# A change to a kernel

A Trainium2 kernel in Tile. Each change is traced through the code before it is run; then its result is given, and at the end why.

## The inputs

From the reference program:

~~~python
D_MODEL = 1024
BATCH = 1
SEQ = 128
DEPTH = 2
DEC_BATCH = 1
DEC_SEQ = 512
PAST_LEN = 128
GRID_W = 64
N_AB = (DEPTH + 1) // 2
N_C = DEPTH // 2
MLA_HEADS = 8
QK_NOPE_DIM = 64
QK_ROPE_DIM = 32
V_HEAD_DIM = 64
Q_LORA_RANK = 384
KV_LORA_RANK = 256
ROPE_BASE = 10000.0
ROPE_AXIS_DIM = QK_ROPE_DIM // 2
Q_BLOCK = 128
ATTN_SCALE = (QK_NOPE_DIM + QK_ROPE_DIM) ** -0.5
GMLP_GROUPS = 8
GMLP_CHUNK = 128
GMLP_WIDTH = D_MODEL // 2
GMLP_GROUP_DIM = GMLP_WIDTH // GMLP_GROUPS
QA_END = Q_LORA_RANK
KVA_END = QA_END + KV_LORA_RANK
KPE_END = KVA_END + QK_ROPE_DIM
IN_AB = KPE_END + 2 * GMLP_WIDTH
MIX_AB = MLA_HEADS * V_HEAD_DIM + GMLP_WIDTH
POOL_WINDOWS = (2, 4, 8, 16)
POOL_GROUP_DIM = D_MODEL // len(POOL_WINDOWS)
D_FF = 4 * D_MODEL
N_MOD = 6
EPS = 1e-6
kernel_name = 'hybrid_mla_gmlp_pool_diffusion_step'
_first_inputs = setup_inputs
_narrow_inputs = setup_inputs
~~~

The reference program's inputs, by name, type and shape:

~~~text
x_prompt: float32 [1, 128, 1024]
x_sample: float32 [1, 512, 1024]
cache_ckv: float32 [1, 1, 128, 256]
cache_kpe: float32 [1, 1, 128, 32]
c: float32 [1, 1024]
c_ctx: float32 [1024]
w_mod: float32 [2, 1024, 6144]
b_mod: float32 [2, 6144]
norm1_g: float32 [2, 1024]
norm2_g: float32 [2, 1024]
w_in_ab: float32 [1, 1024, 1696]
q_a_g: float32 [1, 384]
kv_a_g: float32 [1, 256]
w_q_b: float32 [1, 384, 768]
w_kv_b: float32 [1, 256, 1024]
gmlp_v_g: float32 [1, 512]
w_spatial: float32 [1, 8, 128, 128]
b_spatial: float32 [1, 8, 128]
w_out_ab: float32 [1, 1024, 1024]
w_pool: float32 [1, 4, 256, 256]
pool_scale: float32 [1, 1024]
w_ff1: float32 [2, 1024, 4096]
w_ff2: float32 [2, 4096, 1024]
final_g: float32 [1024]
~~~

## The kernel

This version passes the check below. Parts that the changes do not touch are left out, as marked.

~~~python
from contextlib import ExitStack
import numpy as np
import concourse.bass as bass
import concourse.tile as tile
from concourse import mybir
from concourse._compat import with_exitstack
from concourse.masks import make_identity
F32 = mybir.dt.float32
F32R = mybir.dt.float32r
AF = mybir.ActivationFunctionType
ALU = mybir.AluOpType
AX = mybir.AxisListType
PSUM = bass.MemoryType.PSUM
DRAM = bass.MemoryType.DRAM
D = 1024
KD = D // 128
NS, NP = 512, 128
T = NS + NP
NT = T // 128
NH = 8
NOPE, ROPE, VD = 64, 32, 64
# ... lines 22 to 28 left out
EPS = 1e-6
SCALE = float((NOPE + ROPE) ** -0.5)
PAD = 8
HW = 340
RAWB = 5
POOL_AT = 5
# ... lines 35 to 40 stand in the diff
def segs(c):
    out = []
    if c[0] < NS:
        out.append((c[0], min(c[1], NS), 0))
    if c[1] > NS:
        out.append((max(c[0], NS), c[1], 1))
# ... lines 47 to 50 left out
class Background:
    def __init__(self):
        self.q = []
    def add(self, g):
        self.q.append(g)
    def step(self, n=1):
        while n > 0 and self.q:
# ... lines 58 to 61 left out
            except StopIteration:
                self.q.pop(0)
# ... lines 64 to 66 left out
class Weights:
    def __init__(self, nc, raw):
        self.nc, self.raw = nc, raw
        self.items, self.loaded, self.done = [], 0, 0
        self.raw_live, self.raw_cap, self.tiles, self.live, self.cap = 0, RAWB, {}, 0, 0
        self.raws = {}
        self.slots = None
        self.caps = {}
# ... lines 75 to 80 stand in the diff
    def loads(self):
        while self.loaded < len(self.items):
            key, loads, size, use = self.items[self.loaded]
            self.raw_cap = self.caps.get(key, self.raw_cap)
            if self.raw_live + len(loads) > self.raw_cap:
                return
            ts = []
            for src, shape in loads:
                t = self.raw.tile([128, 1024], F32, tag="raw", name="raw")
# ... lines 90 to 93 left out
                self.nc.sync.dma_start(out=v, in_=src)
                ts.append(t)
# ... lines 96 to 98 left out
    def pump(self, n=1):
        if self.skip:
            self.skip = False
            return
        while n > 0 and self.done < len(self.items):
            key, loads, size, use = self.items[self.done]
            own = self.own.get(key)
            if use is None and own is None and self.live >= self.cap or key == self.hold:
                return
            self.loads()
            if self.done not in self.raws:
                return
            ts = self.raws.pop(self.done)
            if use is None:
                if own is None:
                    w = self.slots.tile([128, 2, 1024], F32R, tag="w", name="w")
                    self.live += 1
                else:
# ... lines 117 to 123 stand in the diff
                rest = None
            else:
                rest = use(ts)
            self.done += 1
            for f in self.later:
                f[0] -= 1
            self.flush(0)
            if rest:
                self.skip = False
                d = self.done
                self.pump()
                rest()
                self.skip = self.done > d
            self.used(len(loads))
            n -= 1
# ... lines 139 to 146 left out
    def need(self, key):
        while key not in self.tiles:
            self.skip = False
            d = self.done
            self.pump(1)
            assert self.done > d, (key, self.items[self.done][0], self.live)
        return self.tiles[key]
    def free(self, key):
        del self.tiles[key]
        self.live -= key not in self.own
@with_exitstack
def body(ctx, tc, a):
    nc = tc.nc
    mm = nc.tensor.matmul
    act = nc.scalar.activation
    vec = nc.vector
    enter = ctx.enter_context
    enter(tc.manual_schedule())
    def pool(name, bufs, side=None, space=None):
        kw = {"reuse_waits": "tile"}
        if side:
            kw["side"] = side
        if space is not None:
            kw["space"] = space
        s = ExitStack()
        p = s.enter_context(tc.tile_pool(name=name, bufs=bufs, **kw))
        return p, s
    const, s_const = pool("const", 1)
    hp, s_hp = pool("hp", 16)
    xp, s_xp = pool("xp", 2)
    rawp, s_raw = pool("rawp", RAWB)
    sc, s_sc = pool("sc", 5)
    dr, s_dr = pool("dr", 1, space=DRAM)
    psa, s_psa = pool("psa", 1, space=PSUM)
    st = Weights(nc, rawp)
    bg = Background()
    def hl(hi, lo, src):
        act(out=hi, in_=src, func=AF.Copy)
        vec.tensor_tensor(out=lo, in0=src, in1=hi.bitcast(F32), op=ALU.subtract)
    NV = a["vecs"].shape[1]
    vecs = const.tile([128, NV], F32, name="vecs")
    cvec = const.tile([128, KD, 2], F32, name="cvec")
    nc.scalar.dma_start(out=cvec, in_=a["cvec"])
    nc.scalar.dma_start(out=vecs, in_=a["vecs"])
    ident = const.tile([128, 128], F32, name="ident")
    make_identity(nc, ident)
    ones = const.tile([128, 1], F32, name="ones")
    nc.gpsimd.memset(ones, 1.0)
    eps = const.tile([128, 1], F32, name="eps")
    nc.gpsimd.memset(eps, EPS)
# ... lines 197 to 205 left out
    sl = const.tile([128, KD, 2], F32, name="sl")
    act(out=sl, in_=cvec, func=AF.Exp, scale=-1.0)
    vec.tensor_scalar(out=sl, in0=sl, scalar1=1.0, scalar2=None, op0=ALU.add)
    vec.reciprocal(sl, sl)
    cs = const.tile([128, KD, 32], F32, name="cs")
    nc.gpsimd.memset(cs, 0.0)
    vec.tensor_tensor(out=cs[:, :, 0:2], in0=cvec, in1=sl, op=ALU.mult)
    modc = {}
    mod_ps = {}
    def mod_use(l, g, k):
        def use(ts):
            if k == 0:
                mod_ps[l, g] = psa.tile([128, 512], F32, tag="mod", name="mod_ps")
            ps = mod_ps[l, g]
            for j in range(4):
                mm(
# ... lines 222 to 226 left out
                    tile_position=(0, 32 * j),
# ... lines 228 to 231 left out
    def mod_end(l, g):
        ps = mod_ps.pop((l, g))
        row = sc.tile([128, 512], F32, tag="modrow", name="modrow", bufs=1)
        vec.tensor_copy(row, ps)
        pt = psa.tile([128, 4, 4, 32], F32, tag="mod", name="mod_pt")
        for i in range(4):
            nc.tensor.transpose(
                pt[:, i, :, :].rearrange("p j c -> p (j c)"), row[:, i * 128:(i + 1) * 128], ident
            )
        m = const.tile([128, 4, 4, 2], F32, name=f"mod{l}{g}")
        b = V["b_mod", l][:, 16 * g:16 * g + 16].rearrange("p (j i) -> p j i", j=4)
        for c in range(2):
            vec.tensor_tensor(
                out=m[:, :, :, c], in0=pt[:, :, :, c].rearrange("p i j -> p j i"), in1=b, op=ALU.add
# ... lines 246 to 249 left out
    def mod_done(l, j, m):
        modc[l, j] = m
        if j == 1 or j == 4:
            gain = V["n1" if j == 1 else "n2", l]
            s = const.tile([128, 8, 2], F32, name=f"s{l}{j}")
# ... lines 255 to 259 left out
        if l == 1 and j == 2:
            gp = const.tile([128, 8, 2], F32, name="gp")
            vec.tensor_tensor(
                out=gp, in0=m, in1=V["pool_scale"].unsqueeze(2).to_broadcast([128, 8, 2]), op=ALU.mult
            )
            vec.tensor_scalar(out=gp[:, 0:2], in0=gp[:, 0:2], scalar1=0.5, scalar2=None, op0=ALU.mult)
            modc[l, j, "p"] = gp
    sel = const.tile([128, 2], F32, name="sel")
    b1 = const.tile([128, KD], F32, name="b1")
    mod0_ps = psa.tile([128, 512], F32, tag="mod", name="mod0_ps")
    mod0_row = sc.tile([128, 512], F32, tag="modrow", name="mod0_row", bufs=1)
    sh0 = const.tile([128, KD, 2], F32, name="sh0")
    s0 = const.tile([128, KD, 2], F32, name="s0")
    modc[0, 0], modc[0, 1, "s"] = sh0, s0
    rows0 = {}
    def mod0_rows(ts, f):
        half = slice(256 * (f % 2), 256 * (f % 2) + 256)
        ps = mod0_ps[:, half]
        for h in range(2):
            for j in range(4):
                mm(
# ... lines 281 to 285 left out
                    tile_position=(0, 32 * j),
                )
        rows0[f] = mod0_row[:, half]
        vec.tensor_copy(rows0[f], ps)
    def mod0_cols(f, p):
        row = rows0.pop(f)
        for i in range(2):
            mm(p[:, 2 * i:2 * i + 2], lhsT=row[:, tok(i)], rhs=sel, start=True, stop=True)
# ... lines 294 to 300 left out
    def add_mod(l, g, ks=range(KD)):
        for k in ks:
            w = a["w_mod"][l, k * 128:(k + 1) * 128, :]
            st.add(
                ("mod", l, g, k),
# ... lines 306 to 311 left out
    def vmod_use(l, j, k):
        def use(ts):
            if k == 0:
                mod_ps[l, j] = [rawp.tile([128, 1024], F32, tag="raw", name=f"acc{c}") for c in range(2)]
            acc, raw = mod_ps[l, j], ts[0]
            w = [cs[:, k, c:c + 1] for c in range(2)]
            if k == 0:
                vec.tensor_scalar(out=acc[0], in0=raw, scalar1=w[0], scalar2=None, op0=ALU.mult)
            else:
                vec.scalar_tensor_tensor(out=acc[0], in0=raw, scalar=w[0], in1=acc[0], op0=ALU.mult, op1=ALU.add)
            if k == KD - 1:
                st.later += [[VM_LAG[0], lambda: vmod_sum(l, j)], [VM_LAG[1], lambda: vmod_end(l, j)]]
            def rest():
                act(out=raw if k else acc[1], in_=raw, func=AF.Copy, scale=w[1])
                if k:
                    nc.gpsimd.tensor_tensor(out=acc[1], in0=acc[1], in1=raw, op=ALU.add)
            return rest
        return use
    def vmod_sum(l, j):
        acc = mod_ps.pop((l, j))
        ps = psa.tile([128, 512], F32, tag="mod", name="mod_ps")
        for q in range(4):
            mm(
                ps[32 * q:32 * q + 32, :], lhsT=one, rhs=acc[q % 2][:, 512 * (q // 2):512 * (q // 2) + 512],
                start=True, stop=True, tile_position=(0, 32 * q),
            )
        row = sc.tile([128, 512], F32, tag="modrow", name="modrow", bufs=1)
        vec.tensor_copy(row, ps)
        mod_ps[l, j] = row
    def vmod_end(l, j):
        row = mod_ps.pop((l, j))
        pt = psa.tile([128, 4, 4, 32], F32, tag="mod", name="vmod_pt")
        for i in range(4):
            nc.tensor.transpose(pt[:, i, :, :].rearrange("p q n -> p (q n)"), row[:, tok(i)], ident)
        m = const.tile([128, 8, 2], F32, name=f"mod{l}{j}")
        for h in range(2):
            b = V["b_mod", l][:, 8 * j + 4 * h:8 * j + 4 * h + 4]
            vec.tensor_tensor(
                out=m[:, 4 * h:4 * h + 4, :], in0=pt[:, :, 2 * h:2 * h + 2, 0],
# ... lines 351 to 353 left out
    def vmods(l):
        for j in range(6):
            for k in range(KD):
                w = a["w_mod"][l, k * 128:(k + 1) * 128, j * 1024:(j + 1) * 1024]
                yield ("mod", l, j, k), [(w, (1024,))], 0, vmod_use(l, j, k)
            yield None
    def tok(t):
        return slice(t * 128, (t + 1) * 128)
    def rows(w, k0, nk, c0, n):
        return w[k0 * 128:(k0 + nk) * 128, c0:c0 + n].rearrange("(k p) n -> p k n", p=128)
# ... lines 364 to 373 left out
    for nm, c0 in (("v", 1184), ("u", 672)):
        for k in range(0, KD, 2):
            st.add((nm, k), [(rows(w_in, k, 2, c0, GW), (2, GW))], 1024)
    for k in range(3):
        st.add(("wq", k), [(a["w_qx"][k * 128:(k + 1) * 128, :], (1024,))], 1024)
    st.add(("ws",), [(a["w_sp"], (1024,))], 1024)
    for k in range(2):
        st.add(("wkv", k), [(a["w_kvx"][k * 128:(k + 1) * 128, :], (1024,))], 1024)
    add_mod(0, 1)
    add_mod(0, 2)
    st.hold = ("mod", 0, 1, 0)
# ... lines 385 to 399 left out
    for l in range(2):
        add_w1(l, 0)
        vm = vmods(1)
        for b in range(1, NFB + 1):
            n0 = len(st.items)
# ... lines 405 to 407 left out
            if l == 0:
                ws, st.items[n0:] = st.items[n0:], []
                for i, w in enumerate(ws):
                    st.items.append(w)
                    v = next(vm, None) if VM_AT[0] <= 8 * b + i < VM_AT[1] else None
                    if v:
                        st.items.append(v)
                        st.caps.setdefault(v[0], RAWB - 2)
    def new_x():
        hs = [xp.tile([128, 4, T], F32, tag="X", name=f"x{i}") for i in range(2)]
        return [hs[k // 4][:, k % 4, :] for k in range(KD)], hs
    x, xh = new_x()
    psp, s_ps = pool("ps0", 6, space=PSUM)
    right0, s_r0 = pool("right0", 1, side="right")
    right, s_r1 = pool("right1", 1, side="right")
    act(out=mod0_row[:, 0:1], in_=eps, func=AF.Sqrt)
    ssx = const.tile([128, NT], F32, name="ssx")
    wkv_t = [right0.tile([128, 2, 1024], F32R, name=f"wkv{k}") for k in range(2)]
    tq = right.tile([128, 2, T], F32, name="tq")
    junk = tq.rearrange("p a t -> p (a t)")[:, 0:1024]
    xr = right.tile([128, KD, T], F32, tag="vn", name="xr")
    xts = xr.rearrange("p k t -> p (k t)").rearrange("p (t n) -> p t n", t=NT)
    for t in range(NT):
        xt = xts[:, t, :]
        nc.sync.dma_start(out=xt, in_=a["x"][tok(t), :])
        act(out=junk, in_=xt, func=AF.Square, accum_out=ssx[:, t:t + 1])
        for q in range(2):
            pt = psp.tile([128, 4, 128], F32, tag="z", name="xt_ps")
            for i in range(4):
                nc.tensor.transpose(pt[:, i, :], xt[:, tok(4 * q + i)], ident)
            vec.tensor_copy(xh[q][:, :, tok(t)], pt)
    st.loads()
    def rsqrt_cols(ss, n, dim, nm, scale=1.0):
        y, t, v = (sc.tile([128, 8], F32, tag="m", name=nm + i, bufs=10)[:, 0:n] for i in "ytv")
        vec.tensor_scalar(out=v, in0=ss, scalar1=1.0 / dim, scalar2=EPS, op0=ALU.mult, op1=ALU.add)
        act(out=y, in_=v, func=AF.Sqrt)
        vec.reciprocal(y, y)
        vec.tensor_tensor(out=t, in0=y, in1=v, op=ALU.mult)
        vec.scalar_tensor_tensor(out=t, in0=t, scalar=-0.5, in1=y, op0=ALU.mult, op1=ALU.mult)
        vec.scalar_tensor_tensor(out=y, in0=t, scalar=1.5, in1=y, op0=ALU.add, op1=ALU.mult)
        if scale != 1.0:
            vec.tensor_scalar(out=y, in0=y, scalar1=scale, scalar2=None, op0=ALU.mult)
        return y
    def subtiles(c):
        n = c[1] - c[0]
        out = [(o, 0) for o in range(0, n - 127, 128)]
        if n % 128:
            out.append((n - 128, 128 - n % 128))
        return out
    def spread(R, y, c):
        for j, (o, skip) in enumerate(subtiles(c)):
            mm(
# ... lines 460 to 462 left out
    class Norm:
        n_made = 0
        def __init__(self, x, c, eng=None):
# ... lines 466 to 469 left out
            self.seen, self.last = 0, []
            self.nm = f"nrm{Norm.n_made}"
            self.psum = lambda: psa.tile([128, 512], F32, tag="a", name="R_ps")
        def new(self, nm):
            return sc.tile([128, 332], F32, tag="n", name=nm)[:, 0:self.n]
        def square(self, k):
            if self.pairs is None:
                q = self.new("sq")
            else:
                if self.seen % 2 == 0:
                    self.pairs.append(new_hc("sq").bitcast(F32))
# ... lines 481 to 486 left out
            elif self.seen < KD - 1:
                self.wait.append(q)
                if self.eng is nc.gpsimd:
                    self.add()
            else:
                self.last.append(q)
# ... lines 493 to 496 left out
        def rest(self):
# ... lines 498 to 501 left out
            for j, (o, _) in enumerate(sub):
                for i, q in enumerate([self.acc] + self.last):
                    mm(cols[:, j:j + 1], lhsT=q[:, o:o + 128], rhs=ones, start=(i == 0), stop=(i == 2))
# ... lines 505 to 513 left out
    def norm_h(N, s, sh, H):
# ... lines 515 to 517 left out
        for k in range(KD + 1):
            if k < KD:
                t = N.new("ht")
                ts.append(t)
                H.append(new_hc(f"h{k}"))
                for c0, c1, m in segs(c):
                    v = slice(c0 - c[0], c1 - c[0])
                    vec.scalar_tensor_tensor(
                        out=t[:, v], in0=x[k][:, c0:c1], scalar=s[:, k, m:m + 1], in1=N.R[:, v],
# ... lines 527 to 529 left out
            if k:
                for c0, c1, m in segs(c):
                    v = slice(c0 - c[0], c1 - c[0])
                    vec.scalar_tensor_tensor(
                        out=H[k - 1][:, 1, v], in0=ts[k - 1][:, v], scalar=sh[:, k - 1, m:m + 1],
                        in1=H[k - 1][:, 0, v].bitcast(F32), op0=ALU.add, op1=ALU.subtract,
# ... lines 536 to 541 stand in the diff
    C0 = ((0, 332), (332, T))
    vec.tensor_reduce(
        out=sel, in_=ident.rearrange("p (j q) -> p q j", j=4)[:, 0:2, :], op=ALU.add, axis=AX.X
    )
    vec.tensor_scalar(out=b1, in0=V["b_mod", 0][:, 8:16], scalar1=1.0, scalar2=None, op0=ALU.add)
    rx = rsqrt_cols(ssx, NT, D, "rx")
    Rx = psa.tile([128, 512], F32, tag="a", name="Rx_ps")
    spread(Rx, rx, (0, NS))
    misc = psp.tile([128, 512], F32, tag="z", name="misc_ps")
    spread(misc[:, 0:NP], rx[:, 4:], (NS, T))
    H = [(new_h(f"hh{k}"), new_h(f"hl{k}")) for k in range(KD)]
    s, sh = modc[0, 1, "s"], modc[0, 0]
    def first_h(k):
        for c0, c1, m, R in ((0, NS, 0, Rx), (NS, T, 1, misc[:, 0:NP])):
            hi, lo = (t[:, c0:c1] for t in H[k])
            xv, b = xr[:, k, c0:c1], sh[:, k, m:m + 1]
            vec.scalar_tensor_tensor(
                out=xv, in0=x[k][:, c0:c1], scalar=s[:, k, m:m + 1], in1=R, op0=ALU.mult, op1=ALU.mult
            )
            act(out=hi, in_=xv, func=AF.Identity, bias=b)
# ... lines 562 to 564 left out
    def low(k, m):
        c0, c1 = (0, NS) if m == 0 else (NS, T)
        vec.scalar_tensor_tensor(
            out=H[k][1][:, c0:c1], in0=xr[:, k, c0:c1], scalar=sh[:, k, m:m + 1],
            in1=H[k][0][:, c0:c1].bitcast(F32), op0=ALU.add, op1=ALU.subtract,
        )
    def mm3(ps, st_, mv, first, last):
        mm(ps, lhsT=st_[0], rhs=mv[0], start=first, stop=False)
        mm(ps, lhsT=st_[0], rhs=mv[1], start=False, stop=False)
        mm(ps, lhsT=st_[1], rhs=mv[0], start=False, stop=last)
    def z_block(nm, items, n, pre=None):
        ps = [psp.tile([128, 512], F32, tag="z", name=f"{nm}_ps") for _ in range(NT)]
        for k0, nk in items:
            w = st.need((nm, k0))
            for k in range(k0, k0 + nk):
# ... lines 580 to 582 left out
                for t in range(NT):
                    mm3(
                        ps[t][:, 0:n],
                        (H[k][0][:, tok(t)], H[k][1][:, tok(t)]),
# ... lines 587 to 593 left out
            if k0 != items[-1][0]:
                st.pump(2)
        return ps
    gkv = right.tile([128, RKV], F32, name="gkv")
    kcs = right.tile([128, 2, NS // 128, ROPE], F32, name="kcs")
    kpe = right.tile([128, 6, ROPE], F32, name="kpe")
    ps_kv = [psp.tile([128, 512], F32, tag="z", name="kv_ps") for _ in range(NT)]
    def kv_step(k):
# ... lines 602 to 605 left out
        for t in range(NT):
            mm3(
                ps_kv[t][:, 0:n],
                (H[k][0][:, tok(t)], H[k][1][:, tok(t)]),
# ... lines 610 to 615 left out
    st.pump(2)
    for f in range(KD + KV_LAG):
        if f < KD:
            if f < KD - 1:
                while f + 1 not in rows0:
                    st.pump()
# ... lines 622 to 651 left out
        vec.tensor_tensor(out=rot[:, 0], in0=kpe[:, 1:5, :], in1=kcs[:, 0], op=ALU.mult)
# ... lines 653 to 657 left out
        vec.tensor_tensor(out=kpe[:, 1:5, :], in0=rot[:, 0], in1=rot[:, 1], op=ALU.add)
# ... lines 659 to 674 left out
    def ckv_post():
        for j in range(6):
# ... lines 677 to 679 left out
            hi = ckvT[0][:, :, tok(j)]
# ... lines 681 to 687 left out
    for k0 in range(0, KD, 2):
        w = st.need(("qa", k0))
        for k in (k0, k0 + 1):
            o = (k - k0) * RQ
            for m in range(3):
                for c in C0:
# ... lines 694 to 703 left out
        if k0 < KD - 2:
            st.pump(2)
    bg.drain()
    ug = [xp.tile([128, NT, GW], F32, tag="X", name=f"ug{i}") for i in range(2)]
    ssq = ug[0].rearrange("p t n -> p (t n)")[:, 0:T]
    qs = ug[1].rearrange("p t n -> p (t n)")[:, 0:3 * T].rearrange("p (m n) -> p m n", m=3)
    for m in range(3):
        for c in C0:
            dst, p = qs[:, m, c[0]:c[1]], ps_qa[m, c][:, 0:c[1] - c[0]]
            if c is C0[0]:
                act(out=dst, in_=p, func=AF.Copy)
            else:
                vec.tensor_copy(dst, p)
    def qa_post():
        for m in range(3):
            g = V["q_a_g"][:, m:m + 1]
            act(out=qaT[0][:, m, :], in_=qs[:, m, :], func=AF.Copy, scale=g)
# ... lines 721 to 725 left out
            vec.scalar_tensor_tensor(
                out=qaT[1][:, m, :], in0=qs[:, m, :], scalar=g, in1=qaT[0][:, m, :].bitcast(F32),
                op0=ALU.mult, op1=ALU.subtract,
# ... lines 729 to 731 left out
        p = psa.tile([128, 512], F32, tag="a", name="ssq_ps")
        for t in range(NT):
            mm(p[:, t:t + 1], lhsT=ssq[:, tok(t)], rhs=ones, start=True, stop=True)
        rq = rsqrt_cols(p[:, 0:NT], NT, RQ, "rq", SCALE)
        yield "stop"
        for c, j0 in (((0, NS), 0), ((NS, T), 4)):
            R = psa.tile([128, 512], F32, tag="a", name="Rq_ps")[:, 0:c[1] - c[0]]
# ... lines 739 to 747 left out
    ssv = const.tile([128, NT], F32, name="ssv")
    vn = right.tile([128, 2, NT, GW], F32R, tag="vn", name="vn")
    for t in range(NT):
        act(out=ug[1][:, t, :], in_=ps_v[t], func=AF.Gelu_apprx_tanh)
    def v_post():
        for t in range(NT):
            junk = sc.tile([128, 512], F32, tag="modrow", name="junk5", bufs=1)
# ... lines 755 to 760 left out
            vec.scalar_tensor_tensor(out=v, in0=v, scalar=rv_[:, t:t + 1], in1=gv, op0=ALU.mult, op1=ALU.mult)
            hl(vn[:, 0, t, :], vn[:, 1, t, :], v)
            yield
    bg.add(v_post())
    ps_u = z_block("u", [(k, 2) for k in range(0, KD, 2)], GW)
    for t in range(NT):
# ... lines 767 to 777 stand in the diff
        for c in C0:
            n = c[1] - c[0]
            p = psp.tile([128, 512], F32, tag="z", name="q_ps")[:, 0:n]
            for k in range(3):
                w = st.need(("wq", k))
                mm3(
                    p,
                    (w[:, 0, tok(h)], w[:, 1, tok(h)]),
                    (qaT[0][:, k, c[0]:c[1]], qaT[1][:, k, c[0]:c[1]]),
                    k == 0,
                    k == 2,
                )
# ... lines 790 to 796 stand in the diff
    for k in range(3):
        st.free(("wq", k))
    bg.drain()
    ws = st.need(("ws",))
    for g in range(8):
        p = psp.tile([128, NT, 64], F32, tag="z", name="gm_ps")
        mm3(
            p,
            (ws[:, 0, tok(g)], ws[:, 1, tok(g)]),
# ... lines 806 to 809 left out
        u = ug[0][:, :, g * 64:(g + 1) * 64]
        vec.scalar_tensor_tensor(out=u, in0=p, scalar=V["b_s"][:, g:g + 1], in1=u, op0=ALU.add, op1=ALU.mult)
    st.free(("ws",))
    wkv = [st.need(("wkv", k)) for k in range(2)]
    s_wk.close()
    s_r1.close()
    kvp, s_kv = pool("kvp", 1)
    kT = [kvp.tile([128, NH, NKEY], F32R, name=f"kT{i}") for i in range(2)]
    vv = kvp.tile([128, 6, NH, 2, VD], F32R, name="vv")
    for i in range(2):
        ev = kT[i].rearrange("p (a b) n -> p a b n", b=2)
        nc.gpsimd.dma_start(
            out=ev[64:128, :, 0, :], in_=ckvT[i][64:128, 2, :].unsqueeze(1).to_broadcast([64, NH // 2, NKEY])
        )
        nc.gpsimd.dma_start(
            out=ev[0:64, :, 1, :], in_=ckvT[i][0:64, 2, :].unsqueeze(1).to_broadcast([64, NH // 2, NKEY])
        )
    for hp_ in range(NH // 2):
        for c0 in (0, 384):
            p = psp.tile([128, 512], F32, tag="z", name="kT_ps")[:, 0:384]
            for k in range(2):
                mm3(
                    p,
                    (wkv[k][:, 0, tok(hp_)], wkv[k][:, 1, tok(hp_)]),
                    (ckvT[0][:, k, c0:c0 + 384], ckvT[1][:, k, c0:c0 + 384]),
# ... lines 835 to 847 stand in the diff
            mm3(
                p,
                (ckvT[0][:, k, tok(j)], ckvT[1][:, k, tok(j)]),
                (wkv[k][:, 0, 512:1024], wkv[k][:, 1, 512:1024]),
                k == 0,
                k == 1,
# ... lines 854 to 876 stand in the diff
            return
        ps = ps_s.tile([128, 2, 512], F32, tag="s", name="s_ps")
        if kind == "s":
            for x0 in range(2):
                mm3(
                    ps[:, x0, 0:320],
                    (Q[h][0][:, tok(t)], Q[h][1][:, tok(t)]),
                    (kT[0][:, h, x0 * 320:(x0 + 1) * 320], kT[1][:, h, x0 * 320:(x0 + 1) * 320]),
                    True,
                    True,
                )
        else:
            for e in range(2):
                mm3(
                    ps[:, 0, e * 128:(e + 1) * 128],
                    (Q[2 * h + e][0][:, NS:T], Q[2 * h + e][1][:, NS:T]),
                    (kT[0][:, 2 * h + e, PAST + NS:NKEY], kT[1][:, 2 * h + e, PAST + NS:NKEY]),
                    True,
                    True,
                )
        cell[i] = ps
    def maxima(i):
        kind, h, t = steps[i]
        if kind == "g":
            return
        ps = cell[i]
        m = sc.tile([128, 8], F32, tag="m", name="m", bufs=10)
        if kind == "s":
            v = ps[:, :, 0:320]
            vec.tensor_reduce(out=m[:, 0:1], in_=v, op=ALU.max, axis=AX.XY, negate=True)
        else:
            v = ps[:, 0, 0:256].rearrange("p (e n) -> p e n", e=2)
            vec.tensor_reduce(out=m[:, 0:2], in_=v, op=ALU.max, axis=AX.X, negate=True)
        cell[i] = (v, m)
    def exps(i):
        kind, h, t = steps[i]
# ... lines 913 to 919 stand in the diff
                accum_out=m[:, 2:3],
            )
        else:
            for e in range(2):
                act(
                    out=P[:, e * 128:(e + 1) * 128], in_=v[:, e, :], func=AF.Exp, bias=m[:, e:e + 1],
                    accum_out=m[:, 2 + e:3 + e],
                )
        cell[i] = (P, m)
    def scale(i):
        kind, h, t = steps[i]
        if kind == "g":
            return
        P, m = cell[i]
        n = 1 if kind == "s" else 2
        w = 640 if kind == "s" else 128
        vec.reciprocal(m[:, 4:4 + n], m[:, 2:2 + n])
        for e in range(n):
            Pe = P[:, e * w:(e + 1) * w]
            nc.gpsimd.tensor_scalar(
                out=Pe, in0=Pe, scalar1=m[:, 4 + e:5 + e], scalar2=1.0, op0=ALU.mult, op1=ALU.mult
            )
    def out_tiles(p_):
# ... lines 943 to 972 stand in the diff
            late = []
            for src, c0, c1 in ((pt, 0, 384), (p2, 384, T)):
                for ci, c in enumerate(C0):
                    a0, a1 = max(c0, c[0]), min(c1, c[1])
                    if a0 < a1:
                        hi, lo = (G[h][ci][:, i_, a0 - c[0]:a1 - c[0]] for i_ in range(2))
                        late.append((hi, lo, src[:, a0 - c0:a1 - c0]))
# ... lines 980 to 1068 stand in the diff
    s_at.close()
    s_kv.close()
    fw, s_fw = pool("fw", 8, side="right")
# ... lines 1072 to 1078 stand in the diff
    for i in range(2):
        nc.gpsimd.dma_start(out=xh[i], in_=xs[:, 4 * i:4 * i + 4, :])
    def residual(ps, d, c, gate, col=None):
        for c0, c1, m in segs(c):
            xv = x[d][:, c0:c1]
            p0 = col(c0) if col else c0 - c[0]
            vec.scalar_tensor_tensor(
                out=xv, in0=ps[:, p0:p0 + c1 - c0], scalar=gate[:, d, m:m + 1], in1=xv, op0=ALU.mult, op1=ALU.add
# ... lines 1087 to 1090 left out
    H = [[], []]
    for ci, c in enumerate(C0):
        n = c[1] - c[0]
        N = Norm(x, c)
        for d0, nd in ((0, 6), (6, 2)) if ci == 0 else ((d, 1) for d in range(KD)):
            pss = [bank("wo_ps", n) for _ in range(nd)]
            for j, k in enumerate(wo_k):
                w = st.need(("wo", k))
                for d in range(d0, d0 + nd):
                    mm3(
                        pss[d - d0],
                        (w[:, 0, tok(d)], w[:, 1, tok(d)]),
# ... lines 1103 to 1113 left out
            if ci and d0 >= 3:
                st.pump()
        bg.add(norm_h(N, modc[0, 4, "s"], modc[0, 3], H[ci]))
        bg.step()
    def mlp(l, C, H, lead, CL, per_d, per_c, mid, tick=None):
        A = {}
        def up(b, f, ci, tick=None):
            n = C[ci][1] - C[ci][0]
            ps = bank("up_ps", n)
            for k in range(KD):
                if k == 4 and tick:
                    tick()
                key = ("w1", l, b, k)
                o = f * 128
                if key not in W1:
                    key, o = ("w1", l, b, k - 1), o + 512
                w = st.need(key)
# ... lines 1131 to 1138 left out
        def square_relu(b, f, pss):
            if (b, f) not in A:
                A[b, f] = fa.tile([128, 2, T], F32R, tag="aa", name="aa")
            aa = A[b, f]
            r = fr.tile([128, 2, 352], F32, tag="r", name="r").rearrange("p a n -> p (a n)")
# ... lines 1144 to 1148 left out
            lo, hi = C[pss[0][0]][0], C[pss[-1][0]][1]
            act(out=aa[:, 0, lo:hi], in_=r[:, lo:hi], func=AF.Copy)
            vec.tensor_tensor(
                out=aa[:, 1, lo:hi], in0=r[:, lo:hi], in1=aa[:, 0, lo:hi].bitcast(F32), op=ALU.subtract
            )
        def down(b, d, c, ps=None, last=True):
            first = ps is None
            if first:
# ... lines 1157 to 1173 left out
        for ci in range(2):
# ... lines 1175 to 1243 left out
    def pool_h(ci):
# ... lines 1245 to 1247 left out
        for g in G_ORDER:
            for k in (2 * g, 2 * g + 1):
                t = N.new("pt")
                vec.tensor_tensor(out=t, in0=x[k][:, c[0]:c[1]], in1=N.R, op=ALU.mult)
                for c0, c1, m in segs(c):
                    v = slice(c0 - c[0], c1 - c[0])
                    p0 = pcol(ci, c0)
                    act(
                        out=hg[ci, g][:, k % 2, p0:p0 + c1 - c0], in_=t[:, v], func=AF.Identity,
                        scale=s[:, k, m:m + 1], bias=sh[:, k, m:m + 1],
# ... lines 1258 to 1274 left out
                own = [rawp.tile([128, 1024], F32, tag="raw", name=f"win{j}") for j in range(2)]
# ... lines 1276 to 1288 left out
    def pool_diff(ci, g):
        c = C1[ci]
        W = 2 << g
        src = cell.pop(("win", g)) if g else None
# ... lines 1293 to 1306 left out
        vec.scalar_tensor_tensor(out=dif, in0=src, scalar=1.0 / W, in1=hv, op0=ALU.mult, op1=ALU.subtract)
        for e, n, at_ in ((0, 1, 0), (1, 2, NS - PAD), (3, 1, T - PAD)):
            if c[0] <= at_ < c[1]:
                v0 = pcol(ci, at_) - p0
                d_, s_, h_ = (
# ... lines 1312 to 1330 left out
        y = rawp.tile([128, D], F32, tag="raw", name="y")
        ss = sc.tile([128, 8], F32, tag="m", name="ssy", bufs=10)
        ps = []
# ... lines 1334 to 1340 left out
        vec.tensor_tensor(out=ss[:, 2:3], in0=ss[:, 0:1], in1=ss[:, 1:2], op=ALU.add)
# ... lines 1342 to 1350 left out
            fg = rawp.tile([128, D], F32, tag="raw", name="fg")
# ... lines 1352 to 1357 left out
    def pool_mm(ci, N):
# ... lines 1359 to 1361 left out
        for g in G_ORDER[1:] + G_ORDER[:1]:
            for m in range(2):
                ps = bank("pool_ps", L)
                for k in range(2):
                    mm(
                        ps, lhsT=wp[g][:, k, tok(m)], rhs=PDs[ci, g][:, k, :],
                        start=(k == 0), stop=(k == 1),
                    )
                residual(ps, 2 * g + m, c, modc[1, 2, "p"], lambda c0: pcol(ci, c0) - p0)
# ... lines 1371 to 1373 left out
    def load_wp():
        src = a["w_pool"].rearrange("g (k p) n -> p g k n", p=128)
        for g in G_ORDER[1:] + G_ORDER[:1]:
            wp[g] = new_hc(f"wp{g}").bitcast(F32).rearrange("p a n -> p (a n)")[:, 0:512]
            wp[g] = wp[g].rearrange("p (k n) -> p k n", k=2)
            nc.sync.dma_start(out=wp[g], in_=src[:, g])
    def tick0(c):
        if c == C0[1]:
            bg.step(3)
    def per_d0(c, d):
        if d == 0:
            norms[c] = Norm(x, c)
            if c == C0[1]:
                norms[c].pairs = []
        norms[c].square(d)
        if c == C0[1]:
# ... lines 1390 to 1394 left out
    def per_c0(c):
        if c == C0[0]:
# ... lines 1397 to 1401 left out
    mlp(0, C0, H, FB, C0, per_d0, per_c0, None, tick0)
    H = [[], []]
    N[1] = Norm(x, C1[1], vec)
    norms[C0[1]].psum = lambda: bank("R_ps", 512)
# ... lines 1406 to 1410 left out
    st.raw_cap = RAWB
    st.caps["w1", 1, 1, 2] = RAWB - 2
    go(g0, 2)
    next_h()
    st.pump(2)
# ... lines 1416 to 1418 left out
    st.pump(2)
    go(g0)
    go(g1)
    st.lo = nc.gpsimd
    for _ in range(4):
        go(g0)
        st.pump()
    st.lo = vec
    run_gen(g0)
    bg.add(g1)
    def mid1(i):
        if i == 3:
            bg.drain()
            st.raw_cap = RAWB
            st.loads()
        if i == MID_AT:
            pool_mm(1, N[1])
            bg.add(norm_h(N[1], modc[1, 4, "s"], modc[1, 3], H[1]))
    mlp(1, C1, H, 2 * FB, ((0, 384), (384, T)), lambda c, d: bg.step(2), lambda c: final(c), mid1)
    for s_ in (s_psm, s_fr, s_fa, s_fw, s_psa, s_dr, s_sc, s_raw, s_xp, s_hp, s_const):
        s_.close()
def _cols(v):
    return np.ascontiguousarray(v.reshape(-1, 128).T)
def _tables():
    f = np.float32
    t = np.arange(NS)
    inv = (f(10000.0) ** (-np.arange(0, 16, 2, dtype=f) / f(16))).astype(f)
    ang = np.stack([(t // 64).astype(f)[:, None] * inv, (t % 64).astype(f)[:, None] * inv], axis=1)
    cos, sin = np.cos(ang).astype(f), np.sin(ang).astype(f)
    c = np.stack([cos, cos], axis=2).reshape(NS, ROPE)
    s = np.stack([-sin, sin], axis=2).reshape(NS, ROPE)
    kcs = np.stack([c, s]).reshape(2, NS // 128, 128, ROPE).transpose(2, 0, 1, 3)
    tq = np.ones((128, 2, T), f)
    for par, (pe, sw) in enumerate(((64, 96), (0, 32))):
        tq[pe:pe + 32, par, 0:NS] = c.T
        tq[sw:sw + 32, par, 0:NS] = s.T
        tq[sw:sw + 32, par, NS:T] = 0.0
    cnt = np.zeros((4, 4, 8), f)
    for g, w in enumerate((2, 4, 8, 16)):
        for e, n in ((0, NS), (2, NP)):
# ... lines 1459 to 1464 left out
def kernel(**inputs):
    import concourse.bacc as _bacc
    from concourse.bass_utils import run_bass_kernel_spmd as _run
    i = {k: np.asarray(v) for k, v in inputs.items()}
    kcs, tq, cnt = _tables()
    w_q = i["w_q_b"][0].reshape(RQ, NH, NOPE + ROPE)
    nope, pe = w_q[..., :NOPE], w_q[..., NOPE:]
    sw = pe.reshape(RQ, NH, 2, 2, 8)[:, :, :, ::-1].reshape(RQ, NH, ROPE)
    even = np.concatenate([nope, pe, sw], axis=-1)
    odd = np.concatenate([pe, sw, nope], axis=-1)
    w_qx = np.stack([even[:, 0::2], odd[:, 1::2]], axis=2).reshape(RQ, NH * 128)
    w_kv = i["w_kv_b"][0].reshape(RKV, NH, 2, 64).transpose(0, 2, 1, 3).reshape(RKV, 1024)
# ... lines 1477 to 1503 left out
    outs = {"y": (T, D), "new_ckv": (NP, RKV), "new_kpe": (NP, ROPE)}
    nc = _bacc.Bacc("TRN2", target_bir_lowering=False, num_devices=1)
    a = {}
    for n in arrays:
        arrays[n] = np.ascontiguousarray(arrays[n])
        a[n] = nc.dram_tensor(n, arrays[n].shape, mybir.dt.from_np(arrays[n].dtype), kind="ExternalInput").ap()
    for n, shape in outs.items():
        a[n] = nc.dram_tensor(n, shape, F32, kind="ExternalOutput").ap()
# ... lines 1512 to 1515 left out
    return (
        y[NS:].reshape(1, NP, D),
        y[:NS].reshape(1, NS, D),
        r["new_ckv"].reshape(1, 1, NP, RKV),
        r["new_kpe"].reshape(1, 1, NP, ROPE),
    )
~~~

## The check

Each version is built for the chip and then run in the instruction-level simulator with its race detector on. The run must end, and the outputs must be finite and agree with the reference within bounds. A version can fail by a data race, a semaphore race, a deadlock, NaN or inf, wrong values, a read of memory that it has not written, or a refusal by the build. The simulator fills memory that was never written with NaN and refuses most reads of bytes that still belong to an earlier tile. Tile gives a tile its slot at its first write; tiles of one tag take their slots in the order in which the code first writes them, while other ready work may be reordered; a deadlock over slots is found when the kernel is built.

## Change 1, to the kernel above

~~~diff
--- before.py
+++ after.py
@@ -35,6 +35,8 @@
 MID_AT = 5
 VM_LAG = 3, 4
 AHEAD = 4
+SPLIT = 8
+SLOW = "ws", "wkv"
 VM_AT = 11, 64
 KV_LAG = 1
 KV_AT = {0: 0, 2: 3, 5: 6}
@@ -75,6 +77,7 @@
         self.lo = nc.vector
         self.own = {}
         self.hold = None
+        self.slow = ()
         self.later, self.skip = [], False
     def add(self, key, loads, size, use=None):
         self.items.append((key, loads, size, use))
@@ -117,7 +120,8 @@
                     w = own()
                 r = ts[0][:, 0:size]
                 self.nc.scalar.activation(out=w[:, 0, 0:size], in_=r, func=AF.Copy)
-                self.lo.tensor_tensor(
+                lo = self.nc.gpsimd if key[0] in self.slow else self.lo
+                lo.tensor_tensor(
                     out=w[:, 1, 0:size], in0=r, in1=w[:, 0, 0:size].bitcast(F32), op=ALU.subtract
                 )
                 self.tiles[key] = w
@@ -536,6 +540,7 @@
                     )
                 yield
     wk, s_wk = pool("wk0", 4, side="right")
+    st.slow = SLOW
     st.slots, st.cap = wk, 4
     for k in range(2):
         st.own["wkv", k] = lambda k=k: wkv_t[k]
@@ -767,11 +772,9 @@
         act(out=ug[0][:, t, :], in_=ps_u[t], func=AF.Gelu_apprx_tanh)
     Q, last = [], []
     def late(*now):
-        if last:
-            lo, t, hi = last.pop()
+        for lo, t, hi in last:
             vec.tensor_tensor(out=lo, in0=t, in1=hi.bitcast(F32), op=ALU.subtract)
-        if now:
-            last.append(now)
+        last[:] = now
     for h in range(NH):
         q = (new_h(f"qh{h}"), new_h(f"ql{h}"))
         Q.append(q)
@@ -790,7 +793,7 @@
             t = sc.tile([128, 332], F32, tag="n", name="qt")[:, 0:n]
             vec.tensor_tensor(out=t, in0=p, in1=tq[:, h % 2, c[0]:c[1]], op=ALU.mult)
             act(out=q[0][:, c[0]:c[1]], in_=t, func=AF.Copy)
-            late(q[1][:, c[0]:c[1]], t, q[0][:, c[0]:c[1]])
+            late((q[1][:, c[0]:c[1]], t, q[0][:, c[0]:c[1]]))
         if h % 2:
             st.pump()
     late()
@@ -835,13 +838,13 @@
                     k == 0,
                     k == 1,
                 )
+            now = []
             for e in range(2):
                 r = slice(64 * e, 64 * e + 64)
-                hi = kT[0][r, 2 * hp_ + e, c0:c0 + 384]
+                hi, lo = (t[r, 2 * hp_ + e, c0:c0 + 384] for t in kT)
                 act(out=hi, in_=p[r, :], func=AF.Copy)
-                vec.tensor_tensor(
-                    out=kT[1][r, 2 * hp_ + e, c0:c0 + 384], in0=p[r, :], in1=hi.bitcast(F32), op=ALU.subtract
-                )
+                now.append((lo, p[r, :], hi))
+            late(*now)
     for j in range(6):
         p = psp.tile([128, 512], F32, tag="z", name="v_ps")
         for k in range(2):
@@ -854,23 +857,23 @@
             )
         p = p.rearrange("p (h d) -> p h d", h=NH)
         act(out=vv[:, j, :, 0, :], in_=p, func=AF.Copy)
-        vec.tensor_tensor(
-            out=vv[:, j, :, 1, :], in0=p, in1=vv[:, j, :, 0, :].bitcast(F32), op=ALU.subtract
-        )
+        late((vv[:, j, :, 1, :], p, vv[:, j, :, 0, :]))
+        if j == 0:
+            act(out=mod0_row[:, 0:1], in_=eps, func=AF.Exp)
+    late()
     s_r0.close()
     s_ps.close()
     at, s_at = pool("at", 1, side="right")
     ps_s, s_pss = pool("ps_s", 2, space=PSUM)
     ps_t, s_pst = pool("ps_t", 2, space=PSUM)
-    PTl = at.tile([128, 4, 5, 128], F32R, name="PTl")
+    PTl = [at.tile([128, 4, 5, 128], F32R, name=f"PTl{i}") for i in range(2)]
     PTh = [at.tile([128, 4, 5, 128], F32R, name="PTh0"), xp.tile([128, 4, 5, 128], F32R, tag="X", name="PTh1")]
-    PTp = [at.tile([128, 2, 128], F32R, name=f"PTp{i}") for i in range(2)]
+    PTp = rawp.tile([128, 4, 2, 128], F32R, tag="raw", name="PTp")
     O, G = {}, {}
     cell = {}
     steps = []
     for p_ in range(NH // 2):
-        steps += [("s", 2 * p_, t) for t in range(4)] + [("s", 2 * p_ + 1, t) for t in range(2)]
-        steps += [("p", p_, 0)] + [("s", 2 * p_ + 1, t) for t in range(2, 4)] + [("g", p_, 0)]
+        steps += [("s", 2 * p_ + e, t) for e in range(2) for t in range(4)] + [("p", p_, 0), ("g", p_, 0)]
     def scores(i):
         kind, h, t = steps[i]
         if kind == "g":
@@ -913,7 +916,7 @@
         if kind == "g":
             return
         v, m = cell[i]
-        P = at.tile([128, 5 * 128], F32, tag="P", name="P", bufs=5)
+        P = at.tile([128, 5 * 128], F32, tag="P", name="P", bufs=4)
         if kind == "s":
             act(
                 out=P.rearrange("p (a b) -> p a b", a=2), in_=v, func=AF.Exp, bias=m[:, 0:1],
@@ -943,30 +946,38 @@
         if p_ not in O:
             O[p_] = [new_hc(f"o{p_}{ci}") for ci in range(2)]
         return O[p_]
+    n_t = [0]
+    def t_bank():
+        if st.items[st.done][0] != st.hold:
+            return ps_t.tile([128, 512], F32, tag="t", name="t_ps")
+        n_t[0] += 1
+        if n_t[0] % 3:
+            return ps_t.tile([128, 512], F32, tag="t", name="t_ps")
+        return psa.tile([128, 512], F32, tag="mod", name="t_ps")
     def transposes(i):
         kind, h, t = steps[i]
         todo = []
         if kind == "s":
             P = cell.pop(i)[0]
-            parts = [t_.rearrange("p t j n -> p (t j n)") for t_ in (PTh[h % 2], PTl)]
+            parts = [t_.rearrange("p t j n -> p (t j n)") for t_ in (PTh[h % 2], PTl[h % 2])]
             for j in range(5):
                 b = 5 * t + j
                 if b % 4 == 0:
-                    cell["pt"] = ps_t.tile([128, 512], F32, tag="t", name="t_ps")
+                    cell["pt"] = t_bank()
                 nc.tensor.transpose(cell["pt"][:, tok(b % 4)], P[:, tok(j)], ident)
                 if b % 4 == 3:
                     v = slice((b - 3) * 128, (b + 1) * 128)
                     todo.append((parts[0][:, v], parts[1][:, v], cell["pt"]))
             return todo
-        pt = ps_t.tile([128, 512], F32, tag="t", name="t_ps")
+        pt = t_bank()
         if kind == "p":
             P = cell.pop(i)[0]
             for e in range(2):
                 nc.tensor.transpose(pt[:, tok(e)], P[:, tok(e)], ident)
-            todo.append((PTp[0], PTp[1], pt[:, 0:256].rearrange("p (j n) -> p j n", j=2)))
+            todo.append((PTp[:, 0], PTp[:, 1], pt[:, 0:256].rearrange("p (j n) -> p j n", j=2)))
         else:
             G[h] = [new_hc(f"g{h}{ci}") for ci in range(2)]
-            p2 = ps_t.tile([128, 512], F32, tag="t", name="t_ps")
+            p2 = t_bank()
             for j in range(NT):
                 dst = pt[:, tok(j)] if j < 3 else p2[:, tok(j - 3)]
                 nc.tensor.transpose(dst, ug[0][:, j, h * 128:(h + 1) * 128], ident)
@@ -980,89 +991,79 @@
             cell["late"] = late
         return todo
     events = {}
-    def merge(i, parts):
-        made, hls = [], []
-        def copies():
-            for ps, c0, n, dst, r in parts:
-                t = at.tile([128, 512], F32, tag="ot", name="ot", bufs=3)
-                act(out=t[0:64, 0:n], in_=ps[64:128, :], func=AF.Copy)
-                made.append(t)
-        def sums():
-            for (ps, c0, n, dst, r), t in zip(parts, made):
-                vec.tensor_tensor(out=t[r, 0:n], in0=ps[0:64, :], in1=t[0:64, 0:n], op=ALU.add)
-        def highs():
-            for (ps, c0, n, dst, r), t in zip(parts, made):
-                for ci, c in enumerate(C0):
-                    a0, a1 = max(c0, c[0]), min(c0 + n, c[1])
-                    if a0 < a1:
-                        v = t[r, a0 - c0:a1 - c0]
-                        hi, lo = (dst[ci][r, j, a0 - c[0]:a1 - c[0]] for j in range(2))
-                        act(out=hi, in_=v, func=AF.Copy)
-                        hls.append((v, hi, lo))
-        def lows():
-            for v, hi, lo in hls:
-                nc.gpsimd.tensor_tensor(out=lo, in0=v, in1=hi.bitcast(F32), op=ALU.subtract)
-        for j, f in enumerate((copies, sums, highs, lows)):
-            events.setdefault(i + j, []).append(f)
+    def pair(ps, n, j, p_, a, b, first, last):
+        for e in range(2):
+            h = 2 * p_ + e
+            rhs = (PTh, PTl)[b][e][:, :, j, :] if n == NS else PTp[:, b, e, :]
+            mm(
+                ps[64 * e:64 * e + 64, 0:n], lhsT=vv[:, j, h, a, :], rhs=rhs,
+                start=first, stop=last, tile_position=(0, 64 * e),
+            )
+    def heads_out(p_, ps, t0, n):
+        o = out_tiles(p_)
+        los = []
+        for ci, c in enumerate(C0):
+            a0, a1 = max(t0, c[0]), min(t0 + n, c[1])
+            if a0 < a1:
+                src = ps[:, a0 - t0:a1 - t0]
+                hi, lo = (o[ci][:, j, a0 - c[0]:a1 - c[0]] for j in range(2))
+                act(out=hi, in_=src, func=AF.Copy)
+                los.append((hi, lo, src))
+        return lows_of(los)
+    TERMS = [(a, b, j) for a, b in ((0, 0), (1, 0), (0, 1)) for j in range(5)]
     def values(i, now):
         kind, h, t = steps[i]
-        if kind == "s" and t == 3:
+        if kind == "s" and h % 2 and t == 3:
             ps = psa.tile([128, 512], F32, tag="a", name="o_ps")
-            for n in range(10):
-                mm(
-                    ps, lhsT=vv[:, n % 5, h].rearrange("p a d -> p (a d)"),
-                    rhs=(PTh[h % 2], PTl)[n // 5][:, :, n % 5, :], start=(n == 0), stop=(n == 9),
-                )
-            o = out_tiles(h // 2)
-            r = slice(64 * (h % 2), 64 * (h % 2) + 64)
-            merge(now, [(ps, 0, NS, o, r)])
+            cell["o"] = ps
+            for n, (a, b, j) in enumerate(TERMS[:SPLIT]):
+                pair(ps, NS, j, h // 2, a, b, n == 0, False)
         elif kind == "p":
+            ps = cell.pop("o")
+            for a, b, j in TERMS[SPLIT:]:
+                pair(ps, NS, j, h, a, b, False, (a, b, j) == TERMS[-1])
+            events.setdefault(now, []).append(lambda: heads_out(h, ps, 0, NS))
+        elif kind == "g":
             ps = psa.tile([128, 512], F32, tag="a", name="op_ps")
-            o = out_tiles(h)
-            for e in range(2):
-                for n in range(2):
-                    mm(
-                        ps[:, tok(e)], lhsT=vv[:, 5, 2 * h + e].rearrange("p a d -> p (a d)"), rhs=PTp[n][:, e, :],
-                        start=(n == 0), stop=(n == 1),
-                    )
-            merge(now, [(ps[:, tok(e)], NS, NP, o, slice(64 * e, 64 * e + 64)) for e in range(2)])
+            for n, (a, b) in enumerate(((0, 0), (1, 0), (0, 1))):
+                pair(ps, NP, 5, h, a, b, n == 0, n == 2)
+            events.setdefault(now, []).append(lambda: heads_out(h, ps, NS, NP))
     def lows_of(todo):
         def f():
             for hi, lo, src in todo:
                 vec.tensor_tensor(out=lo, in0=src, in1=hi.bitcast(F32), op=ALU.subtract)
         return f
     n_st = len(steps)
+    st.raw_cap = RAWB - 1
     st.hold = "wo", 0
     LAG, held = 3, None
-    for i in range(n_st + LAG + 5):
+    for i in range(n_st + LAG + 6):
         todo = []
-        if i < n_st:
-            scores(i)
-        if 0 <= i - LAG < n_st:
-            todo = transposes(i - LAG)
-        st.pump()
-        if 0 <= i - LAG - 1 < n_st:
-            values(i - LAG - 1, i)
-        if 0 <= i - 1 < n_st:
-            scale(i - 1)
-        if i < n_st:
-            maxima(i)
         if held:
             held()
             held = None
+        if i < n_st:
+            scores(i)
+        if i % 3 != 2:
+            st.pump()
+        if 0 <= i - LAG < n_st:
+            todo = transposes(i - LAG)
+        if 0 <= i - LAG - 1 < n_st:
+            values(i - LAG - 1, i)
+        if i < n_st:
+            maxima(i)
+        if 0 <= i - 1 < n_st:
+            scale(i - 1)
+        for hi, lo, src in cell.pop("late", ()):
+            act(out=hi, in_=src, func=AF.Copy)
+            vec.tensor_tensor(out=lo, in0=src, in1=hi.bitcast(F32), op=ALU.subtract)
+        for f in events.pop(i, ()):
+            f()()
         for hi, lo, src in todo:
             act(out=hi, in_=src, func=AF.Copy)
         if i < n_st:
             exps(i)
-        if LAG <= i < n_st + LAG and steps[i - LAG][0] == "s" and steps[i - LAG][2] == 0:
-            held = lows_of(todo)
-        else:
-            lows_of(todo)()
-        for hi, lo, src in cell.pop("late", ()):
-            act(out=hi, in_=src, func=AF.Copy)
-            vec.tensor_tensor(out=lo, in0=src, in1=hi.bitcast(F32), op=ALU.subtract)
-        for f in events.pop(i, ()):
-            f()
+        held = lows_of(todo)
     assert not events
     s_pst.close()
     s_pss.close()
@@ -1072,7 +1073,7 @@
     fa, s_fa = pool("fa", 8, side="right")
     fr, s_fr = pool("fr", 3, side="right")
     psm, s_psm = pool("psm", 6, space=PSUM)
-    st.slots, st.cap, st.hold = fw, 8, None
+    st.slots, st.cap, st.hold, st.raw_cap = fw, 8, None, RAWB
     for k in range(4):
         st.own["w1", 0, 0, k] = lambda: fa.tile([128, 2, 512], F32R, tag="aa", name="w1h")
     x, xh = new_x()
~~~

### Trace

1. The hunks in the diff's order.
   - Constants `SPLIT = 8` and `SLOW`.
   - `Weights.slow`, and the low half of "ws"/"wkv" weights moved to `nc.gpsimd`.
   - `late` now takes a list of triples. It serves Q, then `kT` and `vv` (PSUM tag "z").
   - At `j == 0` of the v loop, a new one-column Exp goes into `mod0_row` (sc pool, tag "modrow").
   - `PTl` doubled, `PTp` moved to `rawp`, tag "raw", P from 5 to 4 buffers, step order changed.
   - `t_bank` takes PSUM tag "mod" at times.
   - `merge` replaced by `pair`/`heads_out` with column tiles. Tag "ot" is gone.
   - Loop order changed, lows delayed one iteration, `raw_cap` 4 and later 5.

2. Is the GpSimd low legal? `lo.tensor_tensor(out=w[:, 1, 0:size], in0=r, in1=w[:, 0, 0:size]...)` has SBUF operands only: raw and weight tiles. The Trainium skill's PSUM page bars GpSimd from PSUM, and none is touched. `SLOW` is a tuple of two names, and `key[0]` of `("ws",)` is "ws". This closes.

3. `late` with triples. For Q, `late((lo, t, hi))` gives `last[:] = ((lo, t, hi),)`, and the next call emits one subtraction. For kT, `now` holds two triples. `hi, lo = (t[...] for t in kT)` yields `kT[0]` as hi and `kT[1]` as lo, and each triple is `(lo, p[r, :], hi)`. The last kT pair is flushed by the call at v `j = 0`, and the final v triple by `late()`, before `s_ps.close()`. At most two "z" banks of six wait on delayed reads. This closes.

4. The Exp write: `act(out=mod0_row[:, 0:1], in_=eps, func=AF.Exp)`. Who owns those bytes at that point? `mod0_row = sc.tile([128, 512], F32, tag="modrow", name="mod0_row", bufs=1)` has a single slot. Its first write is `act(out=mod0_row[:, 0:1], in_=eps, func=AF.Sqrt)`, before the x loads. The passing code next uses it through `mod0_rows` and `mod0_cols`, while the first H tiles are made.

5. Is another "modrow" tile made between those uses and the new Exp? Yes. `v_post` has, for each of five t, `junk = sc.tile([128, 512], F32, tag="modrow", name="junk5", bufs=1)`. It is added by `bg.add(v_post())` before `z_block("u", ...)`, and `bg.drain()` before `ws = st.need(("ws",))` forces it to finish. The instruction using junk is in a left-out line, but the tile is a square's scratch by its place and name. The five junk tiles therefore precede the kT loop and the v loop in code order.

6. Could the Exp be harmless because it only warms a table? The access still counts as an accessor of `mod0_row`. A tile's release depends on all its accessors, and the new Exp is now the last one. With one slot, the first junk5 write needs that release. The release needs the Exp, issued at v `j = 0`.

7. Can the Exp run ahead? `tc.manual_schedule()` is entered at the top, so each queue keeps code order. The Trainium skill's PSUM page says the ScalarE and VectorE queues are strict FIFO. If junk5 is written by ScalarE, the Exp stands behind it on that queue directly. If VectorE writes it, VectorE stops there. ScalarE then reaches `hl(vn[:, 0, t, :], ...)`, whose source v is scaled by a VectorE `scalar_tensor_tensor` behind the junk write, and the Exp stands after that copy. Either way the cycle is junk5 write → release of `mod0_row` → Exp → junk5 write. The new line creates it, since without it the last accessor comes before `v_post`.

8. Does the column-tiled accumulation hold? For e = 0 and 1 the output is partitions 0–63 and 64–127, with tile_position (0, 0) and (0, 64). The skill's PSUM page puts the zero region at bank × written quadrants. So start for e = 1 clears quadrants 2 and 3 only, and e = 0's bits stay. There are 15 TERMS: 8 issued at the "s" step, 7 at the "p" step, with stop on the last. The shapes are 64 × 512 against rhs [128, 4, 128]. This closes.

9. Timing of P transposes, pair 0: steps 0–7 are s, 8 p, 9 g. Step 7 transposes at i = 10, its lows run as `held` at the start of i = 11, and values(7) follows at i = 11. `cell["o"]` is popped at i = 12, and `heads_out` runs in i = 12 through `f()()`. PTp is written at i = 11, lowered at i = 12 and read at i = 13. The next pair's first PTh write is i = 13, after the values of i = 12. For the last pair, step 39 has its values at i = 43, inside the range of 49. `assert not events` holds.

10. PTp in "raw": five slots, `raw_cap` 4. Eight pump iterations come before i = 11, so any earlier fifth load is consumed. Space: PTl adds 10240 bytes per partition to `at`, while PTp −2048, P −2560 and ot −6144 leave −512. No growth.

11. `t_bank`: at t = 0 two banks are opened, later steps one each, and lows of the previous step come before new banks. At most two are live, so one "mod" slot every third time is enough once the mod items are done. Whether the last `mod_end` is issued by then sits in left-out lines and is not counted.

12. Weighing. The attention rewrite holds in slots, order and written bits. The warm-up write into `mod0_row` is met first: it extends that tile's life past five successors in a one-slot tag, a cycle on every schedule that keeps queue order. The forecast is a deadlock over the "modrow" slot, found when the kernel is built. The less likely alternative is that the builder treats it as an access to a tile already replaced.

Verdict before the run: it deadlocks (chance of passing: 7 in 100).

### Result

The version deadlocked.

~~~text
DeadlockException: Deadlock detected!
Tile raw_1091 (needed by I-1092, InstDMACopy from kernel.py::97) is waiting for a slot of tag 'raw' (without tag= or offset=, a tile's tag is its name) of pool 'rawp' (bufs=5); all of that tag's slots are held by raw_1006, raw_809, raw_904, raw_909, raw_967.
Tile junk5_1059 (needed by I-1060, InstActivation from kernel.py::760) is waiting for a slot of tag 'modrow' of pool 'sc' (bufs=1); all of that tag's slots are held by mod0_row_100.
If the tiles on a line above must be live at the same time, raise bufs= for their tag or give some of them another tag.
  line 1513, in kernel: with tile.TileContext(nc) as tc:
~~~

## Trying a fix

Steps 4 to 7 found this: mod0_row_100 holds the one "modrow" slot until the new Exp, while junk5_1059 waits for it at I-1060. The "raw" line for I-1092 is likely a consequence. The Exp needs scratch of its own; tag "m" has ten short-lived slots and adds no space.

~~~diff
--- before.py
+++ after.py
@@ -860,5 +860,6 @@
         late((vv[:, j, :, 1, :], p, vv[:, j, :, 0, :]))
         if j == 0:
-            act(out=mod0_row[:, 0:1], in_=eps, func=AF.Exp)
+            warm = sc.tile([128, 8], F32, tag="m", name="warm", bufs=10)
+            act(out=warm[:, 0:1], in_=eps, func=AF.Exp)
     late()
     s_r0.close()
~~~

The last access to `mod0_row` again precedes `v_post`, so junk5 gets its slot and ScalarE can reach the weight copies that free "raw". The tile `warm` is released by its only write, and the earlier "m" tiles are used up by then. The main remaining risk is hidden so far: `t_bank` may take the single "mod" bank before a delayed `mod_end`, whose timing rests on left-out lines. The "raw" slot for `PTp` adds a smaller one. Chance of passing: 80 in 100.

The patched version was refused by the build.

~~~text
DOES NOT COMPILE: (Matmult: I-1979)Source Kernel "kernel:"File "kernel.py",line 999 [INTERNAL_ERROR] [NCC_IXCG864] ISA check failed
 6# 0x000055C991E6A59B in bin/walrus_driver
[cut]
~~~

### A second try, on top of the first

The first fault is gone: Tile no longer reports a deadlock, and the message, cut at its end, comes from the later code generation. It hid a second fault. Line 999, the source line of I-1979, is likely the `mm` in `pair`, which the change adds. Its `lhsT=vv[:, j, h, a, :]` and `rhs` are F32R, and its output is 64 partitions at `tile_position=(0, 64 * e)`. The Trainium skill's PSUM page says that float32r matmuls force `col_grp=0xf`, all four column groups, whereas e = 1 needs only the upper two. That likely fails the ISA check. The printed column-tiled matmuls that passed, as in `vmod_sum`, read F32 accumulators; the printed F32R ones had 128 columns. The repair tried keeps both heads in one bank without zero-padding `vv`, so both operands are read as F32, bits unchanged.

~~~diff
--- before.py
+++ after.py
@@ -998,5 +998,5 @@
             rhs = (PTh, PTl)[b][e][:, :, j, :] if n == NS else PTp[:, b, e, :]
             mm(
-                ps[64 * e:64 * e + 64, 0:n], lhsT=vv[:, j, h, a, :], rhs=rhs,
+                ps[64 * e:64 * e + 64, 0:n], lhsT=vv[:, j, h, a, :].bitcast(F32), rhs=rhs.bitcast(F32),
                 start=first, stop=last, tile_position=(0, 64 * e),
             )
~~~

F32 operands let the column mask follow the 64-column tile, as in the kernel's other tiled matmuls, and the three terms still sum to the same product. No tile, slot or byte count changes. The risks are that the 64-wide F32 tile meets another encoding limit, since the printed examples are 32 wide, and that the simulator, which has not yet run this version, finds a race or wrong values. The slots have already passed Tile's scheduling. Chance of passing: 80 in 100.

The patched version passed the check.

The run confirms that both patches together pass, though the patched version was not run on a chip. The F32 read was not in the first patched version, so the F32R operands of `pair` brought the refusal; whether the column group or the 64-column width was refused is not shown. Each fault is cured and no order is added. The `pair` products give up their F32R mode. The printed code shows no other place to mend.

## Why change 1 failed

Two rules decide the case. Tile gives a slot at first write and frees it only after every accessor of the tile. `tc.manual_schedule()` keeps ScalarE's instructions in code order, so a release that stands behind its own waiter never comes. In the kernel before the change, the printed `AF.Sqrt` write to `mod0_row` comes before `v_post`, and nothing printed touches the tile once `v_post` has been added.

The second rule is about column tiles. As the second try quotes, a float32r matmul forces the mask of all four column groups, which likely leaves no legal encoding for an output on partitions 64 to 127. The page quoted there states this while describing zero regions, so its link to the refusal is an inference. The run shows that the operands' dtype decided it: with `.bitcast(F32)` on both, the same tile positions build. Before the change `values` used `vv[:, n % 5, h]` with both halves, 128 columns, and no `tile_position`, so the rule was never met there.

On a chip. The build stops while the instructions are being ordered, so no program exists and nothing reaches a chip.

The trace in hindsight. Step 7 decided the deadlock, resting on steps 4 to 6: the Exp is the last accessor of a one-slot tile whose five successors precede it. Those steps hold.

Step 8 closed too early. It checked the written bits and the shapes of the column-tiled matmuls, but not whether F32R operands may be used with such a tile. Step 12 then said that the attention rewrite holds in slots, order and written bits, and the refusal by the build lay outside all three.

Step 11 miscounts in passing: after t = 0 it gives every later step one bank, but the "g" step calls `t_bank()` twice, for `pt` and `p2`. Neither fault depends on this count.

Step 5 took junk's instruction from a left-out line by place and name. The message settles it as an InstActivation, so the first branch of step 7 holds. That the queue keeps code order under `manual_schedule` was likewise assumed, and the result agrees.

Step 10's claim that a fifth load is consumed and step 11's on the "mod" slot rest partly on left-out lines. The patched version keeps `PTp` in tag "raw" and keeps `t_bank`, and it passed, so neither brings a deadlock in this check.

To carry over. When a warm-up or dummy write is added into an old scratch tile, check whether later tiles of the same tag are first written before the new line. With `bufs=1` and the engine's code order kept by `tc.manual_schedule()`, one such late access on the same queue closes a cycle. An access on another queue does so too if it waits, directly or through other queues, on the later tile's first write. When a matmul becomes column-tiled, check the dtype of its operands as well as its zero region and shapes.
